# A change to a kernel

A Trainium2 kernel in Tile. Each change is traced through the code before it is run; then its result is given, and at the end why.

## The inputs

From the reference program:

~~~python
D_MODEL = 1024
BATCH = 1
SEQ = 512
DEPTH = 2
A_HEADS = 8
A_HEAD_DIM = 64
A_WIDTH = A_HEADS * A_HEAD_DIM
A_DECAY_LORA = 64
A_ICLR_LORA = 64
A_GATE_LORA = 128
A_GN_EPS = 64e-5
A_SIZES = (A_WIDTH, A_WIDTH, A_WIDTH, A_DECAY_LORA, A_ICLR_LORA, A_GATE_LORA)
A_COLS = sum(A_SIZES)
B_HEADS = 4
B_KEY_DIM = 64
B_VAL_DIM = 128
B_KEY_WIDTH = B_HEADS * B_KEY_DIM
B_VAL_WIDTH = B_HEADS * B_VAL_DIM
B_GATE_LORA = 16
B_GATE_TAU = 16.0
B_CHUNK = 64
B_NORM_EPS = 1e-5
B_SIZES = (B_KEY_WIDTH, B_KEY_WIDTH, B_VAL_WIDTH, B_VAL_WIDTH, B_GATE_LORA)
B_COLS = sum(B_SIZES)
EVEN_COLS = A_COLS + B_COLS
EVEN_OUT = A_WIDTH + B_VAL_WIDTH
C_HEADS = 8
C_HEAD_DIM = 128
C_WIDTH = C_HEADS * C_HEAD_DIM
C_IDX_HEADS = 4
C_IDX_DIM = 64
C_INDEX_TOPK = 256
C_QBLOCK = 128
C_SIZES = (C_WIDTH, C_HEAD_DIM, C_HEAD_DIM, C_IDX_HEADS * C_IDX_DIM, C_IDX_DIM, C_IDX_HEADS)
ODD_COLS = sum(C_SIZES)
ROPE_THETA = 10000.0
N_EXPERTS = 16
N_GROUPS = 4
TOP_K = 2
D_EXPERT = 256
LN_EPS = 1e-5
~~~

The reference program's inputs, by name, type and shape:

~~~text
x: float32 [1, 512, 1024]
w_in_even: float32 [1, 1024, 3344]
a_mu: float32 [1, 1792]
a_w0: float32 [1, 512]
a_w2: float32 [1, 64, 512]
a_a0: float32 [1, 512]
a_a2: float32 [1, 64, 512]
a_g2: float32 [1, 128, 512]
a_kk_scale: float32 [1, 512]
a_ka_scale: float32 [1, 512]
a_r_k: float32 [1, 8, 64]
a_gn_g: float32 [1, 512]
a_gn_b: float32 [1, 512]
b_gate_w2: float32 [1, 16, 256]
b_gate_b: float32 [1, 256]
b_norm_g: float32 [1, 512]
w_out_even: float32 [1, 1024, 1024]
w_in_odd: float32 [1, 1024, 1604]
c_ik_ln_g: float32 [1, 64]
c_ik_ln_b: float32 [1, 64]
w_out_odd: float32 [1, 1024, 1024]
ln1_g: float32 [2, 1024]
ln1_b: float32 [2, 1024]
ln2_g: float32 [2, 1024]
ln2_b: float32 [2, 1024]
router_w: float32 [1024, 16]
router_bias: float32 [16]
exp_w_gate: float32 [2, 16, 1024, 256]
exp_w_up: float32 [2, 16, 1024, 256]
exp_w_down: float32 [2, 16, 256, 1024]
~~~

## The kernel

This version passes the check below. Parts that the changes do not touch are left out, as marked.

~~~python
import math
from contextlib import ExitStack
import numpy as np
import concourse.bass as bass
import concourse.tile as tile
from concourse import mybir
from concourse._compat import with_exitstack
F32 = mybir.dt.float32
F32R = mybir.dt.float32r
I32 = mybir.dt.int32
BF16 = mybir.dt.bfloat16
AF = mybir.ActivationFunctionType
ALU = mybir.AluOpType
AX = mybir.AxisListType
PSUM = bass.MemoryType.PSUM
DRAM = bass.MemoryType.DRAM
P = 128
T = 512
# ... lines 19 to 29 stand in the diff
LN_EPS = 1e-5
PC_MU, PC_W0, PC_A0, PC_KK, PC_KA, PC_RK, PC_GNG, PC_GNB, PC_GB, PC_NG = 0, 14, 18, 22, 26, 30, 34, 38, 42, 44
NPRM = 48
# ... lines 33 to 38 left out
def split_hi_lo(nc, hi, lo, src):
    return (nc.scalar.copy(hi, src),
            nc.vector.tensor_tensor(lo, src, hi.bitcast(F32), op=ALU.subtract))
# ... lines 42 to 44 left out
    nc.tensor.matmul(out, al, bh, start=False, stop=stop)
def layer0_mixers(tc, k, I, dbg):
    nc = tc.nc
# ... lines 48 to 55 stand in the diff
        NV1, NV2, NSM, NSV, NCH = 13, 4, 3, 2, 1
        prm = cst.tile([P, NPRM], F32, name="prm")
        nc.sync.dma_start(prm, I["prm"])
# ... lines 59 to 62 left out
        xh = xp.tile([P, KC, T], F32R, name="xh", tag="xh")
        xl = xp.tile([P, KC, T], F32R, name="xl", tag="xl")
        first = k.w.get(I["w0"][0], cut=2)
        for c in range(KC):
            xr = vp.tile([P, T], F32, name="xr", tag="v", bufs=NV1)
            nc.sync.dma_start(xr, I["xT"][c * P:(c + 1) * P, :])
            split_hi_lo(nc, xh[:, c], xl[:, c], xr)
        def proj_cm(blk, ncol=P):
            wh, wl = (z[:, 0:KC * ncol].rearrange("p (k c) -> p k c", k=KC)
                      for z in (k.w.get(I["w0x"] if ncol < P else I["w0"][blk], KC * ncol) if blk else first))
            o = ps.tile([P, T], F32, name="pj", tag="pj", bufs=2)
            for c in range(KC):
                mm3(nc, o[:ncol], wh[:, c, :ncol], wl[:, c, :ncol], xh[:, c], xl[:, c], c == 0, c == KC - 1)
            return o
        def shifted(blk, dst):
            o = proj_cm(blk)
            tmp = pm.tile([P, T + 1], F32, name="shtmp", tag="shtmp")
            nc.gpsimd.memset(tmp[:, 0:1], 0.0)
            nc.scalar.activation(tmp[:, 1:T + 1], o, AF.Copy, scale=col(PC_MU, blk))
            nc.vector.scalar_tensor_tensor(dst, o, mcol(PC_MU, blk), tmp[:, 0:T], op0=ALU.mult, op1=ALU.add)
        xwa = pm.tile([P, T], F32, name="xwa", tag="xwa", bufs=1)
        shifted(0, xwa)
        xg = pm.tile([P, T], F32, name="xg", tag="xg", bufs=1)
        shifted(1, xg)
        if dbg:
            dbg("pm_xwa", xwa); dbg("pm_xg", xg)
# ... lines 89 to 96 left out
        rst = cload("c_rst", [P, T])
# ... lines 98 to 105 left out
        nc.scalar.activation(xg, xg, AF.Sigmoid)
        V = lambda name: vp.tile([P, T], F32, name=name, tag="v", bufs=NV1)
        V2 = lambda name: v2p.tile([P, T], F32, name=name, tag="v2", bufs=NV2)
        SM = lambda name, shape=(P, T): ps.tile(list(shape), F32, name=name, tag="sm", bufs=NSM)
        SV = lambda name, shape=(P, T): ps.tile(list(shape), F32, name=name, tag="sv", bufs=NSV)
        tt, stt, ts = nc.vector.tensor_tensor, nc.vector.scalar_tensor_tensor, nc.vector.tensor_scalar
# ... lines 112 to 118 left out
        def spread(small, n, V=V, SM=SM, eng=nc.gpsimd):
            w = V("sprd").rearrange("p (i e d) -> p i e d", i=NT, e=n)
            eng.tensor_copy(w, small.unsqueeze(3).to_broadcast([P, NT, n, P // n]))
            o = SM("sp")
            for i in range(NT):
# ... lines 124 to 129 stand in the diff
            nc.scalar.activation(sg, zp, AF.Sigmoid, bias=col(PC_W0, p))
            ap_ = SM("ap")
            mm(ap_, wa2[64:128, p * P:(p + 1) * P], xwa[64:128], start=True, stop=True)
# ... lines 133 to 148 left out
            pp = rp.tile([P, 8, 65], F32, name="pp", tag="pp")
# ... lines 150 to 156 left out
            ar = rp.tile([P, NT, 2, P], F32, name="ar", tag="ar")
# ... lines 158 to 184 left out
            AQ = rp.tile([P, 8, 256], F32, name="AQ", tag="AQ")
            R = rp.tile([P, NT, 2, P], F32, name="R", tag="R")
            TK = rp.tile([P, NT, 3, P], F32, name="TK", tag="TK")
# ... lines 188 to 242 left out
        def rwkv_solve(d):
            p, AQ, R, TK, xbd, ar, pp, yks, bon = (d[n] for n in ("p", "AQ", "R", "TK", "xbd", "ar", "pp", "yks", "bon"))
            U = sp.tile([P, NT, 2, P], F32, name="U", tag="U")
            for e in range(2):
# ... lines 247 to 259 left out
                z2 = SV("z2", (P, NT, P))
# ... lines 261 to 298 left out
            yp = SV("yp")
# ... lines 300 to 396 left out
        def gla_out():
# ... lines 398 to 404 left out
            for h in range(4):
# ... lines 406 to 413 left out
                if dbg:
                    dbg(f"yb{h}", k.y[:, 4 + h])
        st = [None] * 4
        for tok in L0_ORDER.split():
            if tok[0] == "p":
                st[int(tok[1])] = rwkv_pair(int(tok[1]))
            elif tok[0] == "s":
                rwkv_solve(st[int(tok[1])])
            elif tok[0] == "h":
                gla_heads(int(tok[1]))
            elif tok == "v":
                gla_v()
            elif tok == "c":
                k.constants(V)
            elif tok == "w":
                es2.close()
# ... lines 430 to 432 left out
def behind(tc, a, b, wait=False):
    c, r = mybir.DependencyClass, mybir.DependencyReason
    info = mybir.DependencyInfo(c.Sync, r.DATA) if wait else mybir.DependencyInfo(c.NoSync, r.DATA)
# ... lines 436 to 454 stand in the diff
            if self.flight and len(self.loads) >= self.flight:
                behind(self.tc, ld, self.loads[-self.flight], wait=True)
            self.loads.append(ld)
# ... lines 458 to 464 stand in the diff
    v = pool.tile(shape, F32, name=tag + "v", tag=tag + "v")
    nc.vector.tensor_scalar(v, src, scale, eps, op0=ALU.mult, op1=ALU.add)
# ... lines 467 to 479 left out
    for hf in range(2):
# ... lines 481 to 490 left out
def ln_root(nc, sm, mv, v, y, _=None):
# ... lines 492 to 496 left out
def out_proj_ln(tc, k, L, sm, hp, proj, g, b, order):
    nc = tc.nc
    gw, gs, bw = k.gw[L]
    stt = nc.vector.scalar_tensor_tensor
    B, R, HT, LG = {}, {}, {}, {}
# ... lines 502 to 506 left out
    def turn(i, hf):
        if hf == 0:
            HT[i] = hp.tile([P, KC, P], F32, name="hT", tag="hT")
        tp = k.ps.tile([P, 4, P], F32, name="htp", tag="sm", bufs=3)
        for c in range(4):
            cc = hf * 4 + c
            nc.tensor.transpose(tp[:, c], k.h[:, i, cc * P:(cc + 1) * P], k.ident)
        k.turned = nc.scalar.copy(HT[i][:, hf * 4:hf * 4 + 4], tp)
# ... lines 515 to 520 left out
        R[i] = ln_root(nc, sm, *m)
# ... lines 522 to 524 left out
        k.late = [nc.scalar.activation(t, k.eps, AF.Sigmoid)]
# ... lines 526 to 541 left out
    def rest():
# ... lines 543 to 555 left out
        def late():
# ... lines 557 to 559 left out
    before = None
    for i, hf in order:
# ... lines 562 to 587 left out
    for L in range(2):
# ... lines 589 to 597 left out
def route(nc, k, rp, sm, hp, lg, rest, dbg=None):
    tt, stt, ts = nc.vector.tensor_tensor, nc.vector.scalar_tensor_tensor, nc.vector.tensor_scalar
    R = lambda name, *sh, dt=F32: sm.tile([P] + list(sh), dt, name=name, bufs=1)
    K = lambda name, *sh, dt=F32: k.rp.tile([P] + list(sh), dt, name=name, tag=name)
# ... lines 602 to 607 left out
    pr = R("rpr", 16, 6)
# ... lines 609 to 611 left out
    gs = R("rgs", NT, 4)
    nc.vector.tensor_reduce(gs.rearrange("p i g -> p (i g)"), pr, axis=AX.X, op=ALU.max)
    gm, ing = R("rgm", NT, 1), R("ring", NT, 4)
    nc.vector.tensor_reduce(gm, gs, axis=AX.X, op=ALU.max)
    tt(ing, gs, gm.to_broadcast([P, NT, 4]), op=ALU.is_equal)
    tt(ing, ing, k.desc[:, None, 12:16].to_broadcast([P, NT, 4]), op=ALU.mult)
    nc.vector.tensor_reduce(gm, ing, axis=AX.X, op=ALU.max)
    tt(ing, ing, gm.to_broadcast([P, NT, 4]), op=ALU.not_equal)
    selm = R("rselm", NT, 16)
# ... lines 621 to 623 left out
    m8, r2, r1 = R("rm8", NT, 8), R("rr2", NT, 16), R("rr1", NT, 16)
# ... lines 625 to 629 left out
    M = R("rM", NT, 16, dt=BF16)
    ts(M, r2, BIG, None, op0=ALU.is_equal)
    cum = k.ps.tile([P, NT + 1, 16], F32, name="cum", tag="ch", bufs=1)
    for i in range(NT + 1):
        for j in range(min(i + 1, NT)):
            nc.tensor.matmul(cum[:, i], k.tri if j == i else k.ones, M[:, j], start=j == 0, stop=j == min(i, NT - 1))
# ... lines 636 to 639 left out
    OH = R("roh", 2, NT, 16)
    ts(OH[:, 0], r1, BIG, None, op0=ALU.is_equal)
    stt(OH[:, 1], r2, BIG, OH[:, 0], op0=ALU.is_equal, op1=ALU.subtract)
    L = K("rL", 2, NT, 3, 16, dt=F32R)
    tt(L[:, :, :, 0], OH, k.tok1.unsqueeze(3).to_broadcast([P, 2, NT, 16]), op=ALU.mult)
# ... lines 645 to 651 stand in the diff
    def lists(a, b):
        for n in range(8):
            nc.tensor.matmul(lst[:, a:b].rearrange("p a e -> p (a e)"), E[:, n // NT, n % NT],
                             L[:, n // NT, n % NT, a:b].rearrange("p a e -> p (a e)"), start=n == 0, stop=n == 7)
    lists(0, 1)
    tgt = K("rtgt", 16, dt=I32)
    ts(tgt, lst[:, 0], 1024.0, None, op0=ALU.add)
    gv, den, gf = R("rgv", 2, NT, 1), R("rden", NT, 1), R("rgf", 2, NT, 16)
    tt(tmp, s[:, None].to_broadcast([P, 2, NT, 16]), OH, op=ALU.mult)
    nc.vector.tensor_reduce(gv, tmp, axis=AX.X, op=ALU.add)
    tt(den, gv[:, 0], gv[:, 1], op=ALU.add)
    ts(den, den, ALPHA, None, op0=ALU.mult)
# ... lines 664 to 666 left out
    nc.scalar.copy(L[:, :, :, 1], gf)
    tt(L[:, :, :, 2], gf, L[:, :, :, 1].bitcast(F32), op=ALU.subtract)
    lists(1, 3)
    dl = K("rdl", NT, 2)
    for i in range(NT):
        ts(dl[:, i], lst[:, 0, 14:16], 1024.0 - P * i, None, op0=ALU.add)
    gate = K("rgate", 16)
    nc.scalar.copy(gate, lst[:, 1])
    tt(gate, gate, lst[:, 2], op=ALU.add)
    cnt = K("rcnt", 16)
    nc.vector.tensor_copy(cnt, cum[:, NT])
    mxc = R("rmxc", 1)
    nc.vector.tensor_reduce(mxc, cnt, axis=AX.X, op=ALU.max)
    ovf = K("rovf", 1, dt=I32)
    k.late.append(ts(ovf, mxc, 128.0, None, op0=ALU.is_gt))
    k.route = (rk, L, cnt, ovf, tgt, gate, dl)
    if dbg:
        dbg("r_gate", gate)
def overflow_lists(nc, k, rp):
    tt, stt, ts = nc.vector.tensor_tensor, nc.vector.scalar_tensor_tensor, nc.vector.tensor_scalar
    rk, Lr, cnt = k.route[:3]
    R = lambda name, *sh, dt=F32: rp.tile([P] + list(sh), dt, name=name)
    LB = R("oLB", 2, 3, 16)
    fl = R("ofl", 3, 16)
    for b in range(3):
        lst = k.ps.tile([P, 3, 16], F32, name="olst", tag="sm", bufs=3)
        n_ = 0
        for q in range(2):
            for i in range(NT):
                d = rp.tile([P, 1], F32, name="od", tag="od", bufs=2)
                ts(d, rk[:, q, i], -128.0 * (b + 1), None, op0=ALU.add)
                e_ = rp.tile([P, P], F32R, name="re", tag="re", bufs=2)
                ts(e_, k.iota, d, None, op0=ALU.is_equal)
# ... lines 700 to 704 left out
        ts(fl[:, b], cnt, 128.0 * (b + 1), None, op0=ALU.is_gt)
    f48 = fl.rearrange("p b e -> p (b e)")
    zero, inc, oh = R("ozero", 48), R("oinc", 48), R("ooh", 48)
    nc.vector.memset(zero, 0.0)
    nc.vector.tensor_tensor_scan(inc, f48, zero, 0.0, op0=ALU.add, op1=ALU.add)
    ecol = R("oecol", 3, 16)
    ts(ecol, k.desc[:, None, :].to_broadcast([P, 3, 16]), -1.0, 16.0, op0=ALU.mult, op1=ALU.add)
    tmp = R("otmp", 48)
    V = R("oV", 3, 7)
    srcs = [LB[:, 0].rearrange("p b e -> p (b e)"), LB[:, 1].rearrange("p b e -> p (b e)"), ecol.rearrange("p b e -> p (b e)")]
    for n in range(7):
        stt(oh, inc, float(n + 1), f48, op0=ALU.is_equal, op1=ALU.mult)
        for j, v in enumerate(srcs):
            tt(tmp, v, oh, op=ALU.mult)
            nc.vector.tensor_reduce(V[:, j, n:n + 1], tmp, axis=AX.X, op=ALU.add)
    tgt, ex = R("otgt", 7, dt=I32), R("oex", 7, dt=I32)
    ts(tgt, V[:, 0], 1024.0, None, op0=ALU.add)
    nc.vector.tensor_copy(ex, V[:, 2])
    return tgt, V[:, 1], ex
def overflow_block(nc, k, I, L, xp, hp, yp, xg, tgt, gate, ex, n):
    tt, stt = nc.vector.tensor_tensor, nc.vector.scalar_tensor_tensor
    e = nc.sync.value_load(ex[0:1, n:n + 1], min_val=0, max_val=15)
    nc.gpsimd.indirect_dma_start(out=xg, out_offset=None, in_=k.hD,
                                 in_offset=bass.IndirectOffsetOnAxis(ap=tgt[:, n:n + 1], axis=0),
                                 bounds_check=T - 1, oob_is_err=False)
    xT = xp.tile([P, KC, P], F32, name="oxT", tag="xgh")
    for hf in range(2):
        tp = k.ps.tile([P, 4, P], F32, name="oxtp", tag="sm", bufs=3)
        for c in range(4):
            cc = hf * 4 + c
            nc.tensor.transpose(tp[:, c], xg[:, cc * P:(cc + 1) * P], k.ident)
        nc.scalar.copy(xT[:, hf * 4:hf * 4 + 4], tp)
    gu = k.ps.tile([P, 512], F32, name="ogu", tag="pj", bufs=2)
    for j in range(4):
        w = xp.tile([P, 1024], F32, name="ow", tag="xgl")
        nc.sync.dma_start(w, I["wgu"][L, bass.ds(e, 1), :, j * 1024:(j + 1) * 1024].rearrange("o p c -> (o p) c"))
        for c2 in range(2):
            c = 2 * j + c2
            nc.tensor.matmul(gu, xT[:, c], w[:, c2 * 512:c2 * 512 + 512], start=c == 0, stop=c == KC - 1)
    sg = hp.tile([P, 256], F32, name="osg", tag="sg")
    nc.scalar.activation(sg, gu[:, 0:256], AF.Sigmoid)
    tt(sg, gu[:, 0:256], sg, op=ALU.mult)
    hh = hp.tile([P, 256], F32, name="ohh", tag="ohh", bufs=1)
    stt(hh, sg, gate[:, n:n + 1], gu[:, 256:512], op0=ALU.mult, op1=ALU.mult)
    tp = k.ps.tile([P, 2, P], F32, name="ohtp", tag="sm", bufs=3)
    for f in range(2):
        nc.tensor.transpose(tp[:, f], hh[:, f * P:(f + 1) * P], k.ident)
    ht = hp.tile([P, 2, P], F32, name="oht", tag="hth")
    nc.scalar.copy(ht, tp)
    wd = []
    for f in range(2):
        w = xp.tile([P, 1024], F32, name="ow", tag="xgl")
        nc.sync.dma_start(w, I["wdn"][L, bass.ds(e, 1), f].rearrange("o p c -> (o p) c"))
        wd.append(w)
    ys = yp.tile([P, D], F32, name="oys", tag="ys")
    for hf in range(2):
        cs = slice(hf * 512, hf * 512 + 512)
        yo = k.ps.tile([P, 512], F32, name="oyo", tag="sv", bufs=2)
        for f in range(2):
            nc.tensor.matmul(yo, ht[:, f], wd[f][:, cs], start=f == 0, stop=f == 1)
        nc.scalar.copy(ys[:, cs], yo)
    nc.gpsimd.indirect_dma_start(out=k.Y, out_offset=bass.IndirectOffsetOnAxis(ap=tgt[:, n:n + 1], axis=0),
                                 in_=ys, in_offset=None, bounds_check=T - 1, oob_is_err=False, compute_op=ALU.add)
def moe_ln(tc, k, I, L, w, xgp, xgs, tail, dbg):
    nc = tc.nc
    tt, stt = nc.vector.tensor_tensor, nc.vector.scalar_tensor_tensor
    with ExitStack() as es:
        pool = lambda name, bufs=1, **kw: es.enter_context(tc.tile_pool(name=f"{name}{L}", bufs=bufs, reuse_waits="tile", **kw))
        yp, rp, hp, xp = pool("my", 2), pool("mr"), pool("mh", 2), pool("mx", 2)
        tgt, gate, dl = k.route[4:]
        X, H = {}, {}
        def gather(e):
            xg = xgs[e % 3]
            nc.gpsimd.indirect_dma_start(out=xg, out_offset=None, in_=k.hD,
                                         in_offset=bass.IndirectOffsetOnAxis(ap=tgt[:, e:e + 1], axis=0),
                                         bounds_check=T - 1, oob_is_err=False)
            xh = xp.tile([P, KC, P], F32R, name="xgh", tag="xgh")
            xl = xp.tile([P, KC, P], F32R, name="xgl", tag="xgl")
            for hf in range(2):
                tp = k.ps.tile([P, 4, P], F32, name="xtp", tag="sm", bufs=3)
                for c in range(4):
                    cc = hf * 4 + c
# ... lines 787 to 799 stand in the diff
                    mm3(nc, gu, xh[:, c], xl[:, c], wh[:, cs], wl[:, cs], c == 0, c == KC - 1)
            sg = hp.tile([P, 256], F32, name="sg", tag="sg")
            nc.scalar.activation(sg, gu[:, 0:256], AF.Sigmoid)
            tt(sg, gu[:, 0:256], sg, op=ALU.mult)
            hh = hp.tile([P, 256], F32, name="hh", tag="hh")
            stt(hh, sg, gate[:, e:e + 1], gu[:, 256:512], op0=ALU.mult, op1=ALU.mult)
            H[e] = hh
        def hid_t(e):
            hh = H.pop(e)
# ... lines 809 to 811 left out
            hth = hp.tile([P, 2, P], F32R, name="hth", tag="hth")
            htl = hp.tile([P, 2, P], F32R, name="htl", tag="htl")
            split_hi_lo(nc, hth, htl, tp)
            H[e] = hth, htl
        def down(e):
# ... lines 817 to 823 stand in the diff
                cs = slice(hf * 512, hf * 512 + 512)
                yo = k.ps.tile([P, 512], F32, name="yo", tag="sv", bufs=2)
                for f in range(2):
                    mm3(nc, yo, hth[:, f], htl[:, f], wd[f][0][:, cs], wd[f][1][:, cs], f == 0, f == 1)
                if e >= 14:
                    split_hi_lo(nc, ys[0][:, cs], ys[1][:, cs], yo)
                else:
                    nc.scalar.copy(ys[:, cs], yo)
            if e >= 14:
                Y.append(ys)
                return
            nc.gpsimd.indirect_dma_start(out=k.Y, out_offset=bass.IndirectOffsetOnAxis(ap=tgt[:, e:e + 1], axis=0),
                                         in_=ys, in_offset=None, bounds_check=T - 1, oob_is_err=False, compute_op=ALU.add)
        Y = []
        def further():
            ov = nc.values_load(k.route[3][0:1, 0:1], min_val=0, max_val=1)
            with tc.If(ov > 0):
# ... lines 841 to 865 stand in the diff
        Z = [zp.tile([P, D], F32, name="z", tag="tl") for _ in range(NT)]
        for i in range(NT):
            ld = nc.sync.dma_start(Z[i], k.Y[i * P:(i + 1) * P, :])
        g, b = xgs[1], xgs[2]
        for v, n in ((g, "ln2g"), (b, "ln2b")):
            k.last_load = nc.sync.dma_start(v, I[n][L:L + 1, :].partition_broadcast(P))
            behind(tc, k.last_load, ld)
        S, X, ZP = {}, {}, {}
        def total(i):
            ZP[i] = [k.ps.tile([P, 512], F32, name="zt", tag=("pj", "sv")[i % 2], bufs=2) for _ in range(2)]
            for hf, zp_ in enumerate(ZP[i]):
                cs = slice(hf * 512, hf * 512 + 512)
                nc.tensor.matmul(zp_, k.ident, Z[i][:, cs], start=True, stop=False)
                for o, y in zip(onehot, Y):
# ... lines 880 to 891 left out
        def finish(i):
            X[i] = k.h[:, i] if L == 0 else Z[i]
            stt(X[i], Z[i], S[i][1], b, op0=ALU.mult, op1=ALU.add)
# ... lines 895 to 900 left out
        def gain(i):
            stt(Z[i], Z[i], -0.5, g, op0=ALU.mult, op1=ALU.mult)
            X[i] = k.h[:, i] if L == 0 else Z[i]
            nc.gpsimd.tensor_tensor(X[i], Z[i], b, op=ALU.add)
        for i in range(NT):
            total(i)
        step = {"s": stats, "c": centre, "r": root, "f": finish, "n": norm, "g": gain, "d": lambda i: done(i, X[i])}
        with tc.manual_schedule(engines={mybir.EngineType.DVE}):
            for tok in TAIL[L].split():
                step[tok[0]](int(tok[1]))
def bvec(nc, pool, src, name, n=D):
    t = pool.tile([P, n], F32, name=name)
    nc.sync.dma_start(t, src.partition_broadcast(P))
# ... lines 914 to 920 stand in the diff
        for hf in range(2):
            tp = k.ps.tile([P, 4, P], F32, name="x1tp", tag="sm", bufs=3)
# ... lines 923 to 929 stand in the diff
def dsa(tc, k, I, es, weights, xt, dbg):
    nc = tc.nc
    tt, stt, ts = nc.vector.tensor_tensor, nc.vector.scalar_tensor_tensor, nc.vector.tensor_scalar
    mm = nc.tensor.matmul
    ps = k.ps
    SM = lambda name, shape=(P, 512): ps.tile(list(shape), F32, name=name, tag="sm", bufs=3)
# ... lines 936 to 943 stand in the diff
    ikT = cst.tile([P, T], F32, name="ikT")
    iw = cst.tile([P, NT, 4], F32, name="iw")
    def chunks(name, grp, ncol, lo=None):
        n = 1024 // ncol
        n0 = len(w.loads)
        cw = [w.get(I[name][grp, :, j * n * ncol:min(KC, (j + 1) * n) * ncol], min(KC - j * n, n) * ncol, lo)
              for j in range((KC + n - 1) // n)]
# ... lines 951 to 957 stand in the diff
    ikg, ikb = bvec(nc, cst, I["ikg"], "ikg", 64), bvec(nc, cst, I["ikb"], "ikb", 64)
    def rope(dst, src, tab, nh, hd):
        h2 = hd // 2
        cosb = tab[:, 0:1].unsqueeze(1).to_broadcast([P, nh, 2, h2])
# ... lines 962 to 973 stand in the diff
        for c in range(KC):
            wh, wl = wch(c)
            mm3(nc, o[:, 0:ncol], xh[:, c], xl[:, c], wh, wl, c == 0, c == KC - 1)
        return o
    oik = cst.tile([P, NT, 68], F32, name="oik")
    def kvi(i, wch):
        tsl = slice(i * P, (i + 1) * P)
        o = proj(i, wch, 324)
        kr = wk.tile([P, 1, P], F32, name="kr", tag="kr")
        rope(kr, o[:, 0:128].unsqueeze(1), rq[:, i], 1, 128)
        nc.scalar.copy(vt[:, i], o[:, 128:256])
        nc.scalar.copy(oik[:, i], o[:, 256:324])
        tp = SM("tpk", (P, P))
        nc.tensor.transpose(tp, kr[:, 0], k.ident)
        nc.scalar.copy(kT[:, tsl], tp)
    def iq(i, wch):
        tsl = slice(i * P, (i + 1) * P)
        o = proj(i, wch, 256)
        iqr = wk.tile([P, 4, 64], F32, name="iqr", tag="iqr")
        rope(iqr, o[:, 0:256].rearrange("p (h d) -> p h d", h=4), ri[:, i], 4, 64)
        tp = SM("tpi", (P, 2, P))
        for q in range(2):
            nc.tensor.transpose(tp[:, q], iqr[:, 2 * q:2 * q + 2].rearrange("p h d -> p (h d)"), k.ident)
        nc.scalar.copy(iqT[:, :, tsl], tp)
    def ik():
        o = oik
        ts(iw, o[:, :, 64:68], 1.0 / 16.0, None, op0=ALU.mult)
# ... lines 1001 to 1008 left out
        z = wk.tile([P, NT, 64], F32, name="ikz", tag="iqr")
        tt(z, o[:, :, 0:64], bc(mv[:, :, 0:1]), op=ALU.subtract)
# ... lines 1011 to 1022 stand in the diff
            (nc.gpsimd if a_ else nc.vector).tensor_tensor(z2[:, :, a_].rearrange("p i (a d) -> p i a d", a=2), a, b, op=ALU.add)
        tp = SM("tpik", (P, NT, P))
        for i in range(NT):
            nc.tensor.transpose(tp[:, i], z2[:, i].rearrange("p a d -> p (a d)"), k.ident)
        nc.scalar.copy(ikT.rearrange("p (i t) -> p i t", i=NT), tp)
    qT, mb = {}, {}
    def q(i, hg, wch):
# ... lines 1030 to 1036 stand in the diff
            nc.tensor.transpose(tp[:, h], qr[:, h], k.ident)
        nc.scalar.copy(qT[i][:, hg * 4:hg * 4 + 4], tp)
    def select(i):
        N = (i + 1) * P
# ... lines 1041 to 1052 stand in the diff
            else:
                stt(acc[:, 0:N], rl[:, 0:N], iw[:, i, h:h + 1], acc[:, 0:N], op0=ALU.mult, op1=ALU.add)
        tt(acc[:, i * P:N], acc[:, i * P:N], cm, op=ALU.add)
        for r in range(16):
            m8 = sm.tile([P, 8], F32, name="m8", tag="m8")
            nc.vector.max(m8, acc[:, 0:N])
            nc.vector.match_replace(acc[:, 0:N], m8, acc[:, 0:N], -3e38)
# ... lines 1060 to 1066 stand in the diff
        ol = xt.tile([P, D], F32R, name="tl", tag="tl").rearrange("p (c t) -> p c t", c=KC)
        for hg in range(2):
            PT = [at.tile([P, 4, P], F32, name="PT", tag="PT", bufs=4) for _ in range(i + 1)]
            Lm = []
            for h in range(4):
                lm = at.tile([P, T], F32, name="Lm", tag="Lm", bufs=4)
# ... lines 1073 to 1077 left out
                ts(mx, mx, -sc, None, op0=ALU.mult)
# ... lines 1079 to 1081 left out
                Lm.append(lm)
            for j in range(i + 1):
                tp = SM("ptp", (P, 4, P))
                for h in range(4):
                    nc.tensor.transpose(tp[:, h], Lm[h][:, j * P:(j + 1) * P], k.ident)
                nc.scalar.copy(PT[j], tp)
            op_ = ps.tile([P, 4, P], F32, name="ao", tag="ch", bufs=1)
# ... lines 1089 to 1096 stand in the diff
        iq(i, wb)
# ... lines 1098 to 1105 stand in the diff
                q(i, hg, wq[hg])
        elif tok[0] == "s":
            select(i)
# ... lines 1109 to 1112 left out
    if dbg:
        for i in range(NT):
            dbg(f"att{i}", O[i][0].bitcast(F32))
    return w, hp, lambda c, i: (O[i][0][:, c], O[i][1][:, c])
@with_exitstack
def tile_trunk(ctx, tc, I, out, dbg=None):
    nc = tc.nc
    k = Ctx()
    k.I = I
    k.ps = ctx.enter_context(tc.tile_pool(name="ps", bufs=1, space=PSUM))
    cp = ctx.enter_context(tc.tile_pool(name="cp", bufs=1))
    dp = ctx.enter_context(tc.tile_pool(name="dp0", bufs=1, space=DRAM))
    k.ident = load_const(nc, cp, I, "c_ident", [P, P])
    hy = cp.tile([P, KC * T], F32, name="hy")
    k.rp = ctx.enter_context(tc.tile_pool(name="rp", bufs=1))
    k.y = hy.rearrange("p (c t) -> p c t", c=KC)
    k.h = hy.rearrange("p (i d) -> p i d", i=NT)
    trunk(tc, ctx, k, I, out, dp, dbg)
def trunk(tc, ctx, k, I, out, dp, dbg):
    nc = tc.nc
    with ExitStack() as es:
        def pool(name, bufs=1, to=es, **kw):
            return to.enter_context(tc.tile_pool(name=name, bufs=bufs, reuse_waits="tile", **kw))
        rc = rp = k.rp
        def constants(V):
# ... lines 1138 to 1141 left out
            k.iota = load_const(nc, k.rp, I, "c_iota", [P, P])
# ... lines 1143 to 1161 left out
        def gather_bufs(xgp):
            xgs = [xgp.tile([P, D], F32, name=f"xg{j}", tag=f"xg{j}") for j in range(3)]
            return xgs
        def load_wo(L, w, js, lo=None):
# ... lines 1166 to 1173 left out
        def mixer_out(L, proj, to, hp, order, vec):
            sm = pool(f"sm{L}", 2, to)
            g, b = vec
            for v, n in ((g, "ln1g"), (b, "ln1b")):
                nc.sync.dma_start(v, I[n][L:L + 1, :].partition_broadcast(P))
            with tc.manual_schedule(engines={mybir.EngineType.DVE, mybir.EngineType.Pool}):
                rest = out_proj_ln(tc, k, L, sm, hp, proj, g, b, order)
                route(nc, k, rp, sm, hp, k.lg, rest, dbg)
            if dbg:
                dbg(f"h{L}", k.h); dbg(f"lg{L}", k.lg)
        with ExitStack() as ex:
            with ExitStack() as e1:
                e2 = e1.enter_context(ExitStack())
                k.xp, k.pm = (e2.enter_context(tc.tile_pool(name=n, bufs=b)) for n, b in (("l0x", 1), ("l0pm", 2)))
                o = Ctx()
                def out_first():
                    few = pool("wraw", FEW, e1, side="right")
                    spl = pool("wspl0", NSPL, e1, side="right")
                    o.w = w = Weights(tc, [(few, FEW)], spl, FLIGHT)
                    o.few = few
                    o.yh = k.xp.tile([P, KC, T], F32R, name="yh", tag="xh")
                    o.yl = k.xp.tile([P, KC, T], F32R, name="yl", tag="xl")
                    o.yt = lambda c, i: tuple(z[:, c, i * P:(i + 1) * P] for z in (o.yh, o.yl))
                    for c in YORDER[:-1]:
                        split_hi_lo(nc, o.yh[:, c], o.yl[:, c], k.y[:, c])
                    o.wo = load_wo(0, w, (2, 3, 0, 1))
                    for i in PART:
                        nc.vector.scalar_tensor_tensor(half(i, 0), resid(i, 0), ALPHA, products(o.wo, o.yt, i, 0, YORDER[:-1]),
                                                       op0=ALU.mult, op1=ALU.add)
                def resid(i, hf):
                    x = k.pm.tile([P, T + 1], F32, name="xr", tag="shtmp")[:, 0:T]
                    nc.sync.dma_start(x, I["x"][i * P:(i + 1) * P, hf * 512:hf * 512 + 512])
                    return x
                def proj(i, hf):
                    if hf or i not in PART:
                        nc.vector.scalar_tensor_tensor(half(i, hf), resid(i, hf), ALPHA, products(o.wo, o.yt, i, hf, YORDER),
                                                       op0=ALU.mult, op1=ALU.add)
                    else:
                        nc.vector.tensor_tensor(half(i, hf), half(i, hf), products(o.wo, o.yt, i, hf, YORDER[-1:]), op=ALU.add)
                k.out_first = out_first
# ... lines 1214 to 1248 stand in the diff
    out = np.zeros((len(blocks), P, KC, P), w.dtype)
    for b, idx in enumerate(blocks):
        out[b] = w[:, idx].reshape(KC, P, P).transpose(1, 0, 2)
    return out.reshape(len(blocks), P, KC * P)
def host_layout(inp):
    A = {n: np.asarray(v) for n, v in inp.items()}
    I = {}
    x = A["x"][0]
    I["x"] = x
    I["xT"] = np.ascontiguousarray(x.T)
    r = lambda a, n: list(range(a, a + n))
# ... lines 1260 to 1263 left out
    mu_blocks = list(blocks)
# ... lines 1265 to 1274 left out
    for base, n, cnt in ((PC_W0, "a_w0", 4), (PC_A0, "a_a0", 4), (PC_KK, "a_kk_scale", 4), (PC_KA, "a_ka_scale", 4),
                         (PC_RK, "a_r_k", 4), (PC_GNG, "a_gn_g", 4), (PC_GNB, "a_gn_b", 4), (PC_GB, "b_gate_b", 2),
                         (PC_NG, "b_norm_g", 4)):
        prm[:, base:base + cnt] = A[n][0].reshape(cnt, P).T
# ... lines 1279 to 1286 left out
    I["wgu"] = np.ascontiguousarray(wg).reshape(2, 16, P, KC * 512)
# ... lines 1288 to 1292 left out
        I[n] = np.ascontiguousarray(z).reshape(g, P, KC * len(cols) // g)
# ... lines 1294 to 1316 left out
    same = (s // 64) == (t // 64)
# ... lines 1318 to 1336 left out
    arrays, I = {}, {}
# ... lines 1338 to 1340 left out
        I[name] = nc.dram_tensor(f"in_{name}_dram", a.shape, mybir.dt.from_np(a.dtype), kind="ExternalInput").ap()
# ... lines 1342 to 1346 left out
~~~

## The check

Each version is built for the chip and then run in the instruction-level simulator with its race detector on. The run must end, and the outputs must be finite and agree with the reference within bounds. A version can fail by a data race, a semaphore race, a deadlock, NaN or inf, wrong values, a read of memory that it has not written, or a refusal by the build. The simulator fills memory that was never written with NaN and refuses most reads of bytes that still belong to an earlier tile. Tile gives a tile its slot at its first write; tiles of one tag take their slots in the order in which the code first writes them, while other ready work may be reordered; a deadlock over slots is found when the kernel is built. The race detector takes semaphore waits and drains, with what follows from them, as order. Queue order serves between TensorE's matmuls and transposes, except in the row-tile case below; on another engine it does not order a compute instruction's write after an earlier compute instruction's read, whatever the distance. It also counts as data races, when nothing orders them, two engines on one PSUM bank and 32-partition quadrant, reads included; two matmuls from different row tiles of one tiling mode into one bank and quadrant; and two Pool instructions in which different Q7 cores both read or both write the same 16 partitions, the cores being counted from each operand's start partition. A wait on an engine's compute instruction covers its earlier compute instructions. Most reads of SBUF or PSUM bytes last written under another tensor's name are refused, padding included.

## Change 1, to the kernel above

~~~diff
--- before.py
+++ after.py
@@ -19,11 +19,17 @@
 D = 1024
 NT = T // P
 KC = D // P
-FEW = 3
+FEW = 8
 L0_ORDER = "p0 p1 c s0 v p2 h0 s1 p3 h1 s2 o s3 w"
 YORDER = [4, 5, 6, 7, 0, 1, 2, 3]
 PART = (2, 3, 0, 1)
-NRAW, NSPL, FLIGHT = (14, 4, 11, 10), 6, 3
+NRAW, NSPL, FLIGHT = (11, 4, 11, 2, 3), 5, 3
+HSLOT = ((2, 3, 0, 1), (0, 3, 2, 1))
+FUR = 0
+NPRE, LO0 = (0, 2), (0, 1, 2, 3)
+DORDER, ORD1 = "q0 s3 a0 q3 s2 q2 a3 s1 q1 a2 a1", (0, 3, 2, 1)
+ROPE, LO1 = 512, "pvvp"
+XB, PAD = 0, 2
 TAIL = ["s0 c0 r0 f0 s1 n1 d0 s2 n2 g1 s3 g2 d1 c3 r3 f3 d2 d3", "s0 c0 r0 f0 d0 s1 n1 s2 n2 g1 s3 g2 c3 r3 f3 d1 d2 d3"]
 CDEC = math.exp(-0.5)
 ALPHA = 4.0 ** 0.25
@@ -48,8 +54,10 @@
     with ExitStack() as es:
         pool = lambda name, bufs=1, to=es, **kw: to.enter_context(tc.tile_pool(name=name, bufs=bufs, **kw))
         xp, pm, cst, sml = k.xp, k.pm, pool("l0c"), pool("l0sm")
-        v2p, sp, rp, dr = pool("l0v2"), pool("l0s"), pool("l0r", 2), pool("l0d", 2, space=DRAM)
+        v2p, sp, dr = pool("l0v2"), pool("l0s"), pool("l0d", 2, space=DRAM)
+        rp1 = pool("l0r1")
         es2 = es.enter_context(ExitStack())
+        rps = pool("l0r0", 1, es2), rp1
         k.w = Weights(tc, [(pool("l0wr", 2, es2), 2)], pool("l0ws", 2, es2))
         vp, ln, kq = pool("l0v", 1, es2), pool("l0ln", 1, es2), pool("l0kq", 2, es2)
         ps = k.ps
@@ -124,6 +132,7 @@
                 nc.tensor.transpose(o[:, i * P:(i + 1) * P], w[:, i].rearrange("p e d -> p (e d)"), ident)
             return o
         def rwkv_pair(p):
+            rp = rps[p % 2]
             zp = SM("zp")
             mm(zp, wa2[0:64, p * P:(p + 1) * P], xwa[0:64], start=True, stop=True)
             sg = V("sg")
@@ -436,19 +445,23 @@
     tc.add_manual_dep(a.ins, b.ins.name, info, reason="order of transfers")
 class Weights:
     def __init__(self, tc, raws, split, flight=None):
-        self.tc, self.nc, self.split, self.flight = tc, tc.nc, split, flight
+        self.tc, self.nc, self.flight = tc, tc.nc, flight
+        self.splits = split if isinstance(split, list) else [split]
         self.loads = []
         self.rings(raws)
     def rings(self, raws):
-        self.turn, self.n = [p for p, n in raws for _ in range(n)], 0
+        self.turn, self.n = [r for raw in raws for r in ([raw[0]] * raw[1] if isinstance(raw, tuple) else [raw])], 0
+    def pair(self):
+        self.splits.append(self.splits.pop(0))
+        return [self.splits[-1].tile([P, 1024], F32R, name=n, tag=n) for n in ("wh", "wl")]
     def slot(self):
         self.n += 1
-        return self.turn[(self.n - 1) % len(self.turn)]
+        s = self.turn[(self.n - 1) % len(self.turn)]
+        return s if isinstance(s, bass.AP) else s.tile([P, 1024], F32, name="wr", tag="wr")
     def get(self, src, n=1024, lo=None, cut=1, late=()):
         nc = self.nc
-        r = self.slot().tile([P, 1024], F32, name="wr", tag="wr")
-        h = self.split.tile([P, 1024], F32R, name="wh", tag="wh")
-        l = self.split.tile([P, 1024], F32R, name="wl", tag="wl")
+        r = self.slot()
+        h, l = self.pair()
         for j in range(cut):
             s = slice(j * n // cut, (j + 1) * n // cut)
             ld = nc.sync.dma_start(r[:, s], src[:, s])
@@ -458,7 +471,7 @@
             with ExitStack() as es:
                 for ins in late:
                     es.enter_context(self.tc.issue_after(ins.ins))
-                nc.scalar.copy(h[:, s], r[:, s])
+                self.hi = nc.scalar.copy(h[:, s], r[:, s])
                 (lo or nc.vector).tensor_tensor(l[:, s], r[:, s], h[:, s].bitcast(F32), op=ALU.subtract)
         return h, l
 def rsqrt_col(nc, pool, src, scale, eps, shape, tag):
@@ -645,7 +658,7 @@
     tmp, rk = R("rtmp", 2, NT, 16), K("rk", 2, NT, 1)
     tt(tmp, cum[:, None, 0:NT].to_broadcast([P, 2, NT, 16]), OH, op=ALU.mult)
     nc.vector.tensor_reduce(rk, tmp, axis=AX.X, op=ALU.add)
-    E = hp.tile([P, 2, NT, P], F32R, name="rE", tag="hT")
+    E = k.E or hp.tile([P, 2, NT, P], F32R, name="rE", tag="hT")
     for q in range(2):
         tt(E[:, q], k.iota[:, None, :].to_broadcast([P, NT, P]), rk[:, q].to_broadcast([P, NT, P]), op=ALU.is_equal)
     lst = k.ps.tile([P, 3, 16], F32, name="lst", tag="sm", bufs=3)
@@ -787,13 +800,15 @@
                     nc.tensor.transpose(tp[:, c], xg[:, cc * P:(cc + 1) * P], k.ident)
                 split_hi_lo(nc, xh[:, hf * 4:hf * 4 + 4], xl[:, hf * 4:hf * 4 + 4], tp)
             X[e] = xh, xl
-        def gate_up(e, mid=None):
+        W = {}
+        def chunk(e, j):
+            return w.get(I["wgu"][L, e, :, j * 1024:(j + 1) * 1024], lo=nc.gpsimd if (j in LO0 if e == 0 else j == (1 if e > 13 else 3)) else None,
+                         late=k.late if e < 2 and (e or j > 1) else ())
+        def gate_up(e):
             xh, xl = X.pop(e)
             gu = k.ps.tile([P, 512], F32, name="gu", tag="pj", bufs=2)
             for j in range(4):
-                if j == 2 and mid:
-                    mid()
-                wh, wl = w.get(I["wgu"][L, e, :, j * 1024:(j + 1) * 1024], lo=nc.gpsimd if j == 3 or e == 0 else None, late=k.late if e < 2 and (e or j > 1) else ())
+                wh, wl = W.pop((e, j), None) or chunk(e, j)
                 for c2 in range(2):
                     c = 2 * j + c2
                     cs = slice(c2 * 512, c2 * 512 + 512)
@@ -817,7 +832,7 @@
             hth, htl = H.pop(e)
             wd = [w.get(I["wdn"][L, e, f], late=k.late if e < 2 else ()) for f in range(2)]
             if e >= 14:
-                ys = tuple(w.split.tile([P, D], F32R, name=n, tag=n) for n in ("wh", "wl"))
+                ys = w.pair()
             else:
                 ys = yp.tile([P, D], F32, name="ys", tag="ys")
             for hf in range(2):
@@ -841,25 +856,28 @@
                 tgt2, gate2, ex = overflow_lists(nc, k, rp)
                 for n in range(7):
                     overflow_block(nc, k, I, L, xp, hp, yp, xgs[0], tgt2, gate2, ex, n)
+        for j in range(NPRE[L]):
+            W[0, j] = chunk(0, j)
+        if FUR == -2:
+            further()
         gather(0)
         gather(1)
-        onehot = [xgp.tile([P, NT, P], F32R, name=f"onehot{j}") for j in range(2)]
+        if FUR == -1:
+            further()
+        E = k.E or xgp.tile([P, 2, NT, P], F32R, name="onehot")
+        onehot = [E[:, j] for j in range(2)]
         for j, o in enumerate(onehot):
             tt(o, k.iota[:, None, :].to_broadcast([P, NT, P]), dl[:, :, j:j + 1].to_broadcast([P, NT, P]), op=ALU.is_equal)
         gate_up(0)
         for e in range(16):
-            if e == 15:
+            if e == FUR:
                 further()
             hid_t(e)
             if e + 2 < 16:
                 gather(e + 2)
-            if e + 1 < 15:
+            if e + 1 < 16:
                 gate_up(e + 1)
-                down(e)
-            elif e == 14:
-                gate_up(15, lambda: down(14))
-            else:
-                down(15)
+            down(e)
     zp, done = tail()
     with ExitStack() as es:
         sm = es.enter_context(tc.tile_pool(name=f"msm{L}", bufs=2, reuse_waits="tile"))
@@ -914,7 +932,7 @@
     return t
 def x1_split(nc, k, open_pool):
     xt = k.x1p = open_pool()
-    k.x1 = []
+    k.x1, k.split = [], {}
     def done(i, x):
         h = xt.tile([P, D], F32R, name="th", tag="th").rearrange("p (c t) -> p c t", c=KC)
         l = xt.tile([P, D], F32R, name="tl", tag="tl").rearrange("p (c t) -> p c t", c=KC)
@@ -923,7 +941,7 @@
             for c in range(4):
                 cc = hf * 4 + c
                 nc.tensor.transpose(tp[:, c], x[:, cc * P:(cc + 1) * P], k.ident)
-            last = split_hi_lo(nc, h[:, hf * 4:hf * 4 + 4], l[:, hf * 4:hf * 4 + 4], tp)
+            k.split[i, hf] = last = split_hi_lo(nc, h[:, hf * 4:hf * 4 + 4], l[:, hf * 4:hf * 4 + 4], tp)
         k.x1.append((h, l))
         k.after = last
     return xt, done
@@ -936,8 +954,14 @@
     SV = lambda name, shape=(P, 512): ps.tile(list(shape), F32, name=name, tag="sv", bufs=2)
     pool = lambda name, bufs=1, **kw: es.enter_context(tc.tile_pool(name=name, bufs=bufs, side="right", reuse_waits="tile", **kw))
     at, sm, wk, cst = pool("da", 2), pool("ds", 2), pool("dw", 2), pool("dc")
+    pool("pad").tile([P, PAD * 256], F32, name="pad")
     w = weights()
     hp = pool("dh")
+    turns = [0] * 4
+    def part(j):
+        turns[j] += 1
+        return k.room[j][:, turns[j] % 2 * 512:turns[j] % 2 * 512 + 512]
+    LOS = [nc.gpsimd if c == "p" else None for c in LO1]
     kT = cst.tile([P, T], F32, name="kT")
     vt = cst.tile([P, NT, P], F32, name="vt")
     iqT = hp.tile([P, 2, T], F32, name="iqT", tag="hT")
@@ -951,7 +975,8 @@
         behind(tc, w.loads[n0], k.last_load)
         k.last_load = w.loads[-1]
         return lambda c: tuple(z[:, (c % n) * ncol:(c % n + 1) * ncol] for z in cw[c // n])
-    wa = chunks("w1a", 0, 324)
+    wa = chunks("w1a", 0, 324, LOS[0])
+    if XB: behind(tc, k.split[XB, 0][0], w.hi)
     rq = load_const(nc, cst, I, "c_ropeq", [P, NT, 2, 64])
     ri = load_const(nc, cst, I, "c_ropei", [P, NT, 2, 32])
     cm = load_const(nc, cst, I, "c_caus", [P, P])
@@ -962,12 +987,12 @@
         sinb = tab[:, 1:2].to_broadcast([P, nh, h2])
         s4 = src.rearrange("p h (a d) -> p h a d", a=2)
         v = lambda z: z[:, 0:nh * hd].rearrange("p (h a d) -> p h a d", h=nh, a=2)
-        a = v(wk.tile([P, 512], F32, name="rpa", tag="rpa"))
+        a = v(part(0))
         tt(a, s4, cosb, op=ALU.mult)
-        b = v(wk.tile([P, 512], F32, name="rpb", tag="rpb", bufs=1))
+        b = v(k.room[3][:, 0:512])
         stt(b[:, :, 0], s4[:, :, 1], -1.0, sinb, op0=ALU.mult, op1=ALU.mult)
         tt(b[:, :, 1], s4[:, :, 0], sinb, op=ALU.mult)
-        nc.gpsimd.tensor_tensor(dst.rearrange("p h (a d) -> p h a d", a=2), a, b, op=ALU.add)
+        (nc.gpsimd if nh * hd > ROPE else nc.vector).tensor_tensor(dst.rearrange("p h (a d) -> p h a d", a=2), a, b, op=ALU.add)
     def proj(i, wch, ncol):
         o = ps.tile([P, 512], F32, name="pq", tag="pj", bufs=2)
         xh, xl = k.x1[i]
@@ -1011,12 +1036,12 @@
         tt(z, z, bc(rs), op=ALU.mult)
         tt(z, z, ikg[:, None, :].to_broadcast([P, NT, 64]), op=ALU.mult)
         tt(z, z, ikb[:, None, :].to_broadcast([P, NT, 64]), op=ALU.add)
-        z2 = wk.tile([P, NT, 2, 64], F32, name="ikz2", tag="qr")
+        z2 = part(1).rearrange("p (i a d) -> p i a d", i=NT, a=2)
         v = lambda y: y[:, 0:NT * 64].rearrange("p (i a d) -> p i a d", i=NT, a=2)
-        a = v(wk.tile([P, 512], F32, name="rpa", tag="rpa"))
+        a = v(part(0))
         z4 = z.rearrange("p i (a d) -> p i a d", a=2)
         tt(a, z4, ri[:, :, 0:1].to_broadcast([P, NT, 2, 32]), op=ALU.mult)
-        b = v(wk.tile([P, 512], F32, name="rpb", tag="rpb", bufs=1))
+        b = v(k.room[3][:, 0:512])
         stt(b[:, :, 0], z4[:, :, 1], -1.0, ri[:, :, 1], op0=ALU.mult, op1=ALU.mult)
         tt(b[:, :, 1], z4[:, :, 0], ri[:, :, 1], op=ALU.mult)
         for a_ in range(2):
@@ -1030,7 +1055,7 @@
         if hg == 0:
             qT[i] = at.tile([P, 8, P], F32, name="qT", tag="qT")
         o = proj(i, wch, 512)
-        qr = wk.tile([P, 4, P], F32, name="qr", tag="qr")
+        qr = part(1).rearrange("p (h d) -> p h d", h=4)
         rope(qr, o.rearrange("p (h d) -> p h d", h=4), rq[:, i], 4, 128)
         tp = SM("tpq", (P, 4, P))
         for h in range(4):
@@ -1041,12 +1066,12 @@
         if i == 0:
             mb[0] = cm
             return
-        acc = wk.tile([P, T], F32, name="acc", tag="acc", bufs=1)
+        acc = k.room[3][:, 512:1024]
         for h in range(4):
             hs = slice(64 * (h % 2), 64 * (h % 2) + 64)
             sp = SV("isc")
             mm(sp[:, 0:N], iqT[hs, h // 2, i * P:(i + 1) * P], ikT[hs, 0:N], start=True, stop=True)
-            rl = wk.tile([P, T], F32, name="rl", tag="rl")
+            rl = part(2)
             nc.scalar.activation(rl[:, 0:N], sp[:, 0:N], AF.Relu)
             if h == 0:
                 ts(acc[:, 0:N], rl[:, 0:N], iw[:, i, h:h + 1], None, op0=ALU.mult)
@@ -1060,7 +1085,7 @@
         mb[i] = at.tile([P, T], F32, name="mb", tag="mb")
         ts(mb[i][:, 0:N], acc[:, 0:N], -3e38, -1e30, op0=ALU.not_equal, op1=ALU.mult)
     sc = 128.0 ** -0.5
-    O = []
+    O = {}
     def attend(i):
         N = (i + 1) * P
         oh = xt.tile([P, D], F32R, name="th", tag="th").rearrange("p (c t) -> p c t", c=KC)
@@ -1089,8 +1114,8 @@
             for j in range(i + 1):
                 mm(op_.rearrange("p h t -> p (h t)"), vt[:, j], PT[j].rearrange("p h t -> p (h t)"), start=j == 0, stop=j == i)
             split_hi_lo(nc, oh[:, hg * 4:hg * 4 + 4], ol[:, hg * 4:hg * 4 + 4], op_)
-        O.append((oh, ol))
-    wb = chunks("w1b", 0, 256, nc.gpsimd)
+        O[i] = oh, ol
+    wb = chunks("w1b", 0, 256, LOS[1])
     for i in range(NT):
         kvi(i, wa)
     for i in range(NT):
@@ -1098,8 +1123,8 @@
         if i == 0:
             ik()
     with tc.issue_after(k.after[0].ins), tc.issue_after(k.after[1].ins):
-        wq = [chunks("w1q", 0, 512), chunks("w1q", 1, 512, nc.gpsimd)]
-    for tok in "q0 s1 q1 a0 s2 q2 a1 s3 q3 a2 a3".split():
+        wq = [chunks("w1q", 0, 512, LOS[2]), chunks("w1q", 1, 512, LOS[3])]
+    for tok in DORDER.split():
         i = int(tok[1])
         if tok[0] == "q":
             for hg in range(2):
@@ -1214,35 +1239,43 @@
                 layer0_mixers(tc, k, I, dbg)
                 w, few, c = o.w, o.few, YORDER[-1]
                 split_hi_lo(nc, o.yh[:, c], o.yl[:, c], k.y[:, c])
-                raws = [(pool("wraw0", NRAW[0], e1, side="right"), NRAW[0]), (few, FEW)]
+                raws = [(few, FEW), (pool("wraw0", NRAW[0], e1, side="right"), NRAW[0])]
                 w.rings(raws)
                 xgp = pool("xg0_", 1, e1, side="right")
                 xgs = gather_bufs(xgp)
+                k.E = xgp.tile([P, 2, NT, P], F32R, name="rE")
                 nc.gpsimd.memset(xgs[0], 0.0)
                 mixer_out(0, proj, e2, pool("hTp", 1, e2), [(i, hf) for i in (2, 3, 0, 1) for hf in range(2)], xgs[1:])
                 e2.close()
-                w.rings(raws + [(pool("wraw0b", NRAW[1], e1, side="right"), NRAW[1])])
-                moe_ln(tc, k, I, 0, w, xgp, xgs,
-                       lambda: x1_split(nc, k, lambda: pool("x1t", NT, ex)), dbg)
+                elow = e1.enter_context(ExitStack())
+                low = pool("wrawb", NRAW[1], elow)
+                w.rings(raws + [(low, NRAW[1])] + [k.h[:, i] for i in HSLOT[0]])
+                moe_ln(tc, k, I, 0, w, xgp, xgs, lambda: elow.close() or x1_split(nc, k, lambda: pool("x1t", NT, ex)), dbg)
             if dbg:
                 dbg("x1", k.h)
+            few = pool("wraw1", 3, side="right")
+            room = pool("room", side="right")
+            k.room = [room.tile([P, D], F32, name=f"room{j}") for j in range(4)]
             with ExitStack() as e1:
-                w, hp, yt = dsa(tc, k, I, e1, lambda: Weights(tc, [(pool("wraw1", 3, e1, side="right"), 3)], pool("wspl1", 8, e1, side="right")),
-                                k.x1p, dbg)
+                w, hp, yt = dsa(tc, k, I, e1, lambda: Weights(tc, [(few, 3)], [p for n in (5, 3) for p in [pool(f"wspl{n}", n, e1, side="right")] * n]), k.x1p, dbg)
                 lnp = pool("lnp1", 1, e1)
+                k.E = None
                 wo = load_wo(1, w, range(NT), nc.gpsimd)
                 def proj(i, hf):
                     nc.vector.scalar_tensor_tensor(half(i, hf), half(i, hf), ALPHA, products(wo, yt, i, hf, range(KC)),
                                                    op0=ALU.mult, op1=ALU.add)
-                mixer_out(1, proj, e1, hp, [(i, hf) for i in range(NT) for hf in range(2)],
+                mixer_out(1, proj, e1, hp, [(i, hf) for i in ORD1 for hf in range(2)],
                           [lnp.tile([P, D], F32, name=n) for n in ("ln1g", "ln1b")])
         with ExitStack() as e1:
+            right = lambda name, n: (pool(name, n, e1, side="right"), n)
+            raws = [(few, 3)] + k.room + [right("wraw2", NRAW[2])]
             xgp = pool("xg1_", 1, e1, side="right")
             xgs = gather_bufs(xgp)
             for xg in xgs:
                 nc.gpsimd.memset(xg, 0.0)
-            w = Weights(tc, [(pool(f"wraw2{n}", NRAW[n], e1, side="right"), NRAW[n]) for n in (2, 3)],
-                        pool("wspl2", NSPL, e1, side="right"), FLIGHT)
+            spl = right("wspl2", NSPL)[0]
+            raws += [k.h[:, i] for i in HSLOT[1]] + [right("wraw3", NRAW[3]), right("wraw4", NRAW[4])]
+            w = Weights(tc, raws, spl, FLIGHT)
             moe_ln(tc, k, I, 1, w, xgp, xgs, lambda: (
                 pool("zt", NT, e1), lambda i, x: nc.sync.dma_start(out[i * P:(i + 1) * P, :], x)), dbg)
 def _blocks(w, blocks):
~~~

### Trace

1. The hunks, in order.
- Constants: FEW 8, NSPL 5, NRAW (11,4,11,2,3), FUR 0, NPRE (0,2), ROPE 512, XB 0, PAD 2.
- `l0r` (2 bufs) becomes `l0r0` (in `es2`) and `l0r1`; `rwkv_pair` takes `rps[p % 2]`.
- `Weights`: `pair()` rotates split pools (tags wh, wl); a raw slot may be a fixed AP; `self.hi` is kept.
- `route`: `E` is `k.E` in layer 0.
- `chunk`, prefetch `W`, new `lo` engines; `ys = w.pair()`.
- `further()` moves from e=15 to e=0; `onehot` sits in `E`; `down(e)` follows `gate_up(e+1)`.
- `k.split` is bookkeeping.
- `dsa`: tile `pad`; rpa, rpb, qr, ikz2, acc, rl move into `k.room[0..3]`; the rope add changes engine; `O` is a dict; `DORDER`.
- `trunk`: new rings including `k.h[:, i]` and `k.room`, pool `wrawb`, `wspl5`/`wspl3`, `ORD1`.

2. `rps`. The order is p0 p1 s0 p2 s1 p3 s2 s3. p2 needs `l0r0` after s0, p3 needs `l0r1` after s1, and both solves come earlier in the code. `es2.close()` at "w" follows s2, the last user of `l0r0`. Any use of `rp` outside `rwkv_pair` would be in lines left out.

3. `further()` at e=0: which slots are held across the `tc.If`? `gather(0)`, `gather(1)` and `gate_up(0)` have been traced. `xp` has 2 bufs. X[0] is consumed; X[1] holds one xgh and one xgl slot until `gate_up(1)`, which lies after the block. One slot of each tag is free.
- `oxT` (xgh) needs one slot and is done after the eight `ogu` matmuls.
- The four `ow` tiles of the j loop (xgl) are each read by two matmuls and can follow one another in a single slot.
- pj, sg, hth, ys, sv: `gu` and `sg` of expert 0 are finished. `H[0]` holds tag hh, and the block uses `ohh`. No `hth`, `ys` or `yo` exists yet.

4. Do `wd[0]` and `wd[1]` deadlock on the single xgl slot? Code order is (hf0,f0), (hf0,f1), (hf1,f0), (hf1,f1). `wd[1]` cannot be written until `wd[0]` is released, which needs (hf1,f0). That matmul reads `ht[:, 0]` and `wd[0]`, and first-writes the second `oyo`. Tag sv has `bufs=2` and both slots are free by step 3. The first writes of `oyo` stay in code order, and ready work may be reordered. The order (0,0), (1,0), load `wd[1]`, (0,1), (1,1) is therefore open. The two groups sit in two live PSUM tiles, so in different banks. The Trainium skill, "PSUM — Partial Sum Buffer", states that a first matmul clears written-bits only in its own bank, so interleaving keeps both sums. There is no cycle.

5. Data in the early block. `xgs[0]` was cleared by `nc.gpsimd.memset(xgs[0], 0.0)` and gathered into, so rows skipped by `bounds_check` are finite. Its next user is `gather(3)`, on the same tile. The adds into `k.Y` now precede those of `down(0..13)`; all name the same tile, and only the order of summation changes. `rk`, `Lr` and `cnt` are finished in `route`.

6. Split slots, NSPL=5. `gate_up` uses each pair in its own two `mm3` groups. e=14: `wd` 2 plus `ys` 1 makes 3. e=15: `ys`(14) is still live, plus 2 plus 1 makes 4 ≤ 5. Layer 1 prefetches `W[0,0]` and `W[0,1]`: 2 pairs, popped in `gate_up(0)`; `gather(0)` needs neither.

7. `k.E`, [P,2,NT,P] F32R. `route` writes both halves with `tt(E[:, q], …)`; `lists(0, 1)` and `lists(1, 3)` read them. `moe_ln` then overwrites `E[:, j]` under the same name, a write after read on one tile, which Tile orders with a wait. `overflow_lists` builds its own `e_`. In layer 1 `k.E = None` gives the hT tile and a fresh `onehot`, both fully written first.

8. `k.h[:, i]` as raw slots. The layer 0 ring is 8+11+4+4 = 27 slots, so loads 24 to 27 land in h[2], h[3], h[0], h[1]. Each is [P,1024] F32, the shape of `wr`, and is written whole before `nc.scalar.copy(h[:, s], r[:, s])`. Is h still needed? `gather` reads `k.hD`; `total` reads `Z[i]`, loaded from `k.Y`; `finish` and `gain` only write `k.h[:, i]`. The gates carry `ts(den, den, ALPHA, …)` in their denominator, which fits a residual held unscaled in `k.Y`. Lines 880 to 891 and the stores of h are left out. In the printed lines nothing reads h after the overwrite.

9. `k.room`, four [P,1024] tiles. `part(j)` alternates columns 512:1024 and 0:512. `a` (room0) and `b` (room3[0:512]) are read over the same `0:nh*hd` they wrote: 128, 256, 512. `z2` needs 4·2·64 = 512 and `qr` 4·128 = 512. `acc` is room3[512:1024], disjoint from `b`; h=0 writes `0:N` first. `rl` writes `0:N` before its read. `nh * hd > 512` is never true, so the add runs on VectorE with two SBUF inputs from partition 0, which is legal. It follows its producers on that engine through tracked tiles. In layer 1's MoE each room tile is loaded whole under its own name.

10. `DORDER`: q0 s3 a0 q3 s2 q2 a3 s1 q1 a2 a1.
- qT (2 bufs): 0 is freed at a0; 3 and 2 are live; a3 frees one before q1.
- mb (2 bufs): 3 and 2 are live; a3 precedes s1. Neither order holds s0, so `mb[0]` is set as before.
- th/tl (4 bufs, held by `k.x1`): a0 takes the slot of x1[0], freed at q0; a3 follows q3 and q2; a2 and a1 follow q1.
- s3 reads `ikT[:, 0:512]`, `iqT` and `iw`, all written before the loop.
`O[i]` is keyed, so `ORD1` = (0,3,2,1) fetches the right tiles. Layer 0 already feeds `out_proj_ln` a permuted order.

11. `wspl5`/`wspl3`. `wa` has 3 chunks (n=3) and `wb` 2 (n=4): calls 1 to 5 fill `wspl5`. `wq` has 8 chunks: 6 to 8 go to `wspl3`, 9 to 13 to `wspl5` once `kvi` and `iq` end. All 8 are live until q1, in exactly 3+5 slots. `wo` continues at call 14 and waits for q1, which does not depend on it.

12. Space in KiB per partition. Layer 0 before: 12+48+56+16+16 = 148; after: 32+40+44+16+16 = 148. Layer 1 MoE before: 84+48+16 = 148; after: 12+16+44+16+40+8+12 = 148. `dsa`: the removed tags 4+2+4+2+4 = 16 equal `room`; `pad` adds 2 and is never touched. The call of `out_first` (12 KiB more than before) is left out, so that total cannot be formed. Pool nesting: `elow.close()` precedes `x1t` on the left; `wraw1` and `room` open on the right after `e1` closes.

13. Engine moves of `lo`. GpSimd reads `r` and `h` and writes `l`, all SBUF from partition 0, so each core keeps its own 16 partitions. `XB` = 0 skips the new `behind`.

14. Weighing. No fault is certain. The riskiest new place is the overflow block with one xgl slot, closed by `tag="sv", bufs=2` and the reordering in step 4; a build deadlock is the failure to expect if that order were not taken. Next is the overwrite of `k.h`, closed by `nc.sync.dma_start(Z[i], k.Y[…])` as the tail's source. The version should pass.

Verdict before the run: it passes the check (chance of passing: 62 in 100).

### Result

The version deadlocked.

~~~text
DeadlockException: Deadlock detected!
Tile oxT_4045 (needed by I-3836, BassTileConditionalBlock from kernel.py::855) is waiting for a slot of tag 'xgh' of pool 'mx0' (bufs=2); only 1 of that tag's slots is held (by xgh_3750), but this control-flow block can't start until as many are free as its body uses.
Tile wh_4596 (needed by I-4599, InstTensorCopy from kernel.py::474) is waiting for a slot of tag 'wh' (without tag= or offset=, a tile's tag is its name) of pool 'wspl0' (bufs=5); all of that tag's slots are held by wh_4537, wh_4549, wh_4561, wh_4573, wh_4590.
Tile wr_5116 (needed by I-5119, InstDMACopy from kernel.py::467) is waiting for a slot of tag 'wr' (without tag= or offset=, a tile's tag is its name) of pool 'wraw0' (bufs=11); all of that tag's slots are held by wr_4595, wr_4648, wr_4660, wr_4672, wr_4684, wr_4701, wr_4707, wr_4760, wr_4772, wr_4784, wr_5104.
If the tiles on a line above must be live at the same time, raise bufs= for their tag or give some of them another tag.
  line 1376, in kernel: with tile.TileContext(nc) as tc:
~~~

## Trying a fix

The first line says that the conditional block cannot start until as many slots of tag `xgh` in `mx0` (bufs=2) are free as its body uses; `xgh_3750` holds one. With `FUR = 0`, `gather(1)` precedes `further()`, so X[1] stays held until `gate_up(1)`, traced after it. That call's `gu` shares tag `pj` with the block's earlier-written `ogu`, so it cannot pass the block. Four pairs of `gate_up(1)` and one of `down(0)` then fill the five `wh` slots; the eleven slots of `wraw0` back up behind `wr_4595`. Those two lines are consequences. The block needs a point where no X is held. `FUR = -1` holds two; `FUR = 15` undoes the move; `FUR = -2` stands before both gathers and stays early.

~~~diff
--- before.py
+++ after.py
@@ -26,5 +26,5 @@
 NRAW, NSPL, FLIGHT = (11, 4, 11, 2, 3), 5, 3
 HSLOT = ((2, 3, 0, 1), (0, 3, 2, 1))
-FUR = 0
+FUR = -2
 NPRE, LO0 = (0, 2), (0, 1, 2, 3)
 DORDER, ORD1 = "q0 s3 a0 q3 s2 q2 a3 s1 q1 a2 a1", (0, 3, 2, 1)
~~~

Before `gather(0)` every slot of `mx`, `mh` and `my` is free, and the PSUM users traced earlier finish without the block. Layer 1 holds two prefetched `wh`/`wl` pairs there, tags that the block never uses. `xgs[0]` is already cleared, and `gather(0)` follows on the same tile. Space is unchanged. The risk is a second fault that this deadlock hid, in layer 1's split pools, the `k.h` raw slots or left-out lines. Chance of passing: 75 in 100.

The patched version passed the check.

The run confirms that with `FUR = -2` the build ends and the check passes; the patched version was not run on a chip. The patch cures the fault for the check. Which calls own the five `wh` pairs was inferred, and no run tested that. The `FUR == -1` branch still stands and would hold two `xgh` slots.

## Why change 1 failed

The deciding rule comes from the message: for a tag whose tiles in the block are all allocated in its body, a control-flow block starts only when as many slots of the tag are free as its body uses. The printed body takes seven `oxT` tiles on a tag with two slots, so both must be free.

Before the change, `gate_up(15, ...)` had consumed the last `X` by the time `further()` came at `e == 15`. That placement protected the block.

On a chip. The build stops while the instructions are being ordered, so no program exists and nothing reaches a chip.

The trace in hindsight. Step 3 found the holder and closed on it wrongly. It states that "X[1] holds one xgh and one xgl slot until `gate_up(1)`", then "`oxT` (xgh) needs one slot". It assumed without checking that a `tc.If` body takes slots tile by tile, as straight-line code does. What the old placement protected was never listed.

Step 4's "There is no cycle" rests on the same assumption. By the message's rule `xgl` likely blocks too, with the `ow` tiles in the body and `X[1]` holding a slot, though the message does not name `xgl`. In the patched version no `xgh` or `xgl` tile is live at the block.

Step 14 ranked the block riskiest and named a build deadlock, but tied it to matmul reordering. The counts in steps 6, 8 and 12 recount correctly.

To carry over. When a `tc.If` block moves, list every tag that its body allocates and count the slots of that tag held across the block by tiles with a reader placed after it. For a tag whose tiles in the block are all allocated in its body, the block starts only when as many slots are free as its body uses. A held slot is harmless if enough others are free; here the body uses both slots, so one free slot of two does not do.
